# A change to a kernel

A Trainium2 kernel in Tile. Each change is traced through the code before it is run; then its result is given, and at the end why.

## The inputs

From the reference program:

~~~python
D_MODEL = 1024
BATCH = 1
SEQ = 256
DEPTH = 2
CHUNK = 64
N_MIXERS = 2
MIX_WIDTH = D_MODEL // 2
SGU_CHUNK = 128
SGU_HEADS = 4
SGU_HEAD_DIM = MIX_WIDTH // SGU_HEADS
CONV_WIDTH = 3
N_MEM = 256
XA_HEADS = 4
XA_HEAD_DIM = MIX_WIDTH // XA_HEADS
N_EXPERTS = 16
N_GROUPS = 4
GROUP_SIZE = N_EXPERTS // N_GROUPS
TOP_K = 2
D_EXPERT = D_MODEL // 2
N_A = (DEPTH + 1) // 2
N_B = DEPTH // 2
ALPHA = (2 * DEPTH) ** 0.25
BETA = (8 * DEPTH) ** -0.25
LN_EPS = 1e-5
GLA_HEADS = 4
GLA_DK = 64
GLA_DV = 128
GLA_GATE_RANK = 16
GLA_GATE_TEMP = 16.0
GLA_CHUNK = 64
DIFF_HEADS = 4
DIFF_DK = 64
DIFF_DV = 128
N_BUCKETS = 32
MAX_DISTANCE = 128
MLA_HEADS = 16
MLA_Q_LORA = 256
MLA_KV_LORA = 128
MLA_NOPE = 64
MLA_ROPE = 32
MLA_DV = 64
ROPE_THETA = 10000.0
D_FF = 2816
N_EXPERTS_2 = 8
Q_BLOCK = 128
DEEPNORM_ALPHA = (2 * DEPTH) ** 0.25
DEEPNORM_BETA = (8 * DEPTH) ** -0.25
N_EVEN = (DEPTH + 1) // 2
N_ODD = DEPTH // 2
EVEN_IN = sum(EVEN_IN_WIDTHS)
ODD_OUT = MLA_HEADS * MLA_DV
def setup_inputs(seed=0):
    out = dict(first_inputs(seed))
    for name, value in second_inputs(seed + 1).items():
        if name != "x":
            out[name + "_2"] = value
    return out
def setup_inputs(seed=0):
    import zlib
    import numpy as np
    out = dict(_drawn_inputs(seed))
    spreads = {}
    factors = {'sgu_ln_g': 3.819,
     'sgu_b': 3.033,
     'gla_gate_up_2': 2.756,
     'gla_gate_bias_2': 5.897,
     'gla_norm_gain_2': 8.0,
     'diff_norm_gain_2': 8.0,
     'mla_q_norm_gain_2': 8.0,
     'mla_kv_norm_gain_2': 8.0}
    for name, (base, spread) in spreads.items():
        noise = np.random.default_rng([zlib.crc32(name.encode()), seed]).standard_normal(out[name].shape)
        drawn = base * np.exp(spread * noise) if base else spread * noise
        out[name] = jnp.asarray(drawn.astype(out[name].dtype))
    for name, factor in factors.items():
        out[name] = (out[name] * factor).astype(out[name].dtype)
    return out
~~~

## The kernel

This version passes the check below. Parts that the changes do not touch are left out, as marked.

~~~python
from contextlib import ExitStack
import numpy as np
import concourse.bass as bass
import concourse.tile as tile
from concourse import mybir
from concourse._compat import with_exitstack
F32 = mybir.dt.float32
F32R = mybir.dt.float32r
BF = mybir.dt.bfloat16
I32 = mybir.dt.int32
AF = mybir.ActivationFunctionType
OP = mybir.AluOpType
AX = mybir.AxisListType
ET = mybir.EngineType
PSUM = bass.MemoryType.PSUM
DRAM = bass.MemoryType.DRAM
D = 1024
T = 256
# ... lines 19 to 33 left out
class Stream:
    def __init__(self, k, chunks, ahead=1, limit=None, pools=None):
        self.k, self.chunks, self.ahead = k, chunks, ahead and AHEAD
        self.p_raw, self.p_hl = pools or (k.p_raw, k.p_hl)
        self.small = pools is not None
        self.loaded, self.done, self.pos = 0, 0, 0
        self.raw, self.ready, self.room = [], [], {}
        self.limit = len(chunks) if limit is None else limit
    def load(self, upto, parts=1):
        k = self.k
        while self.loaded < min(upto, len(self.chunks)):
            src, halves, whole = self.chunks[self.loaded]
            if whole == "hl":
                raw = self.p_hl.tile([128, 1024 * halves], F32, name="whl", tag="whl")
            else:
                raw = self.p_raw.tile([128, 1024 * halves], F32, name="raw", tag="raw")
            src = src() if callable(src) else src
            n = 1024 * halves // parts
            for i in range(parts):
                k.nc.sync.dma_start(raw[:, half(i, n)], src[:, half(i, n)])
            self.raw.append((raw, halves, whole))
            self.loaded += 1
    def _split(self):
        k, nc = self.k, self.k.nc
        if self.small:
            src, halves, whole = self.chunks[self.done]
        else:
            self.load(self.done + 1)
            raw, halves, whole = self.raw.pop(0)
        room = self.room.pop(self.done, None)
        self.done += 1
        out = []
        for h in range(halves):
            if self.small:
                r = self.p_raw.tile([128, 1024], F32, name="raw", tag="raw")
                nc.sync.dma_start(r, src[:, half(h, 1024)])
            else:
                r = raw[:, half(h, 1024)]
# ... lines 72 to 74 left out
            hl = room[h] if room else self.p_hl.tile([128, 2, 1024], F32R, name="whl", tag="whl")
# ... lines 76 to 97 left out
    def tile(self, shape, dt, name, tag=None):
        if self.pool is not None and tag not in self.tags:
            return self.pool.tile(shape, dt, name=name, tag=tag)
        self.n += 1
        return self.k.p_ps.tile(shape, dt, name=name, tag=f"b{self.banks[self.n % len(self.banks)]}")
# ... lines 103 to 150 left out
class Kern:
    def __init__(self, ctx, tc, a, upto):
        self.ctx, self.tc, self.nc, self.a, self.upto = ctx, tc, tc.nc, a, upto
        nc = self.nc
        def pool(name, bufs, **kw):
            return ctx.enter_context(tc.tile_pool(name=name, bufs=bufs, **kw))
        self.p_c = pool("const", 1)
        self.p_raw = pool("raw", N_RAW)
        self.p_hl = pool("hl", N_HL)
        self.p_x = pool("x", 2)
        self.p_xt = pool("xt", 1)
        self.p_s = pool("small", 2)
        self.p_d = pool("dram", 1, space=DRAM)
        self.p_ps = pool("banks", 1, space=PSUM)
        self.region = None
    def consts(self):
        nc, a = self.nc, self.a
        c = self.c = self.p_c.tile([128, C_N], F32, name="consts")
        nc.sync.dma_start(c, a["consts"])
        self.par = self.p_c.tile([128, P_N], F32, name="par")
        nc.sync.dma_start(self.par, a["par"])
        self.ident = c[:, C_ID:C_ID + 128]
        self.ones = c[:, C_ONES:C_ONES + 128]
        self.iota = c[:, C_IOTA:C_IOTA + 128]
# ... lines 175 to 180 stand in the diff
    def order(self, on):
        if on:
            self.region = self.tc.manual_schedule(engines={ET.DVE})
            self.region.__enter__()
        elif self.region is not None:
            self.region.__exit__(None, None, None)
            self.region = None
    def split(self, hi, lo, src):
        self.nc.scalar.activation(hi, src, AF.Copy)
        self.nc.vector.tensor_tensor(lo, src, hi, op=OP.subtract)
    def mm(self, out, lhsT, rhs, start, stop):
        self.nc.tensor.matmul(out, lhsT, rhs, start=start, stop=stop, skip_group_check=True)
    def mm3(self, out, pairs, start=True, stop=True):
        n = len(pairs)
        for i, ((sh, sl), (mh, ml)) in enumerate(pairs):
            self.mm(out, sh, mh, start and i == 0, False)
            self.mm(out, sh, ml, False, False)
            self.mm(out, sl, mh, False, stop and i == n - 1)
    def pair(self, out, jobs, start=True, stop=True):
# ... lines 200 to 209 left out
        s = half(t)
        self.mm3(ps, [((xh[:, k, s], xl[:, k, s]), w[k]) for k in (order or range(len(w)))])
    def lin_b(self, w, xt, ps, nb=2):
        xh, xl = xt
        for b in range(nb):
            s = half(b)
            self.mm3(ps[:, b, :], [((wh[:, s], wl[:, s]), (xh[:, k, :], xl[:, k, :]))
                                   for k, (wh, wl) in enumerate(w)])
    def new_xt(self):
        xh = self.p_xt.tile([128, 8, 256], F32R, name="xh", tag="xh")
        xl = self.p_xt.tile([128, 8, 256], F32R, name="xl", tag="xl")
        return xh, xl
    def xt_room(self, h):
        return self.p_xt.tile([128, 2, 1024], F32R, name=f"room{h}", tag="xh" if h == 0 else "xl")
    def load_act(self, src, xt, stream=None):
        raw = self.p_raw.tile([128, 8, 256], F32, name="xraw", tag="raw")
        for q in range(4):
            s = half(q, 2)
            self.nc.sync.dma_start(raw[:, s], src[:, s])
# ... lines 229 to 245 stand in the diff
        v = self.p_s.tile([128, n], F32, name="rqv")
        nc.vector.tensor_scalar(v, var, mul, eps, op0=OP.mult, op1=OP.add)
        g = self.p_s.tile([128, n], I32, name="rqg")
        nc.vector.tensor_scalar(g, v.bitcast(I32), 1, None, op0=OP.logical_shift_right)
        nc.vector.tensor_scalar(g, g, -1.0, float(0x5f3759df), op0=OP.mult, op1=OP.add)
        y = g.bitcast(F32)
        t = self.p_s.tile([128, n], F32, name="rqt")
        for i in range(3):
            nc.vector.tensor_tensor(t, y, y, op=OP.mult)
            nc.vector.scalar_tensor_tensor(t, t, -0.5, v, op0=OP.mult, op1=OP.mult)
            nc.vector.scalar_tensor_tensor(out if i == 2 else y, t, 1.5, y, op0=OP.add, op1=OP.mult)
    def ln_rs(self, st):
        nc = self.nc
        new = lambda name, dt=F32: self.p_s.tile([128, 1], dt, name=name)
        mv = self.p_s.tile([128, 2], F32, name="bnmv")
        v, g, y, t, rs = new("lnv"), new("lng", I32), new("lny"), new("lnt"), new("lnrs")
        stt, ts = nc.vector.scalar_tensor_tensor, nc.vector.tensor_scalar
        g0 = g.bitcast(F32)
# ... lines 264 to 282 left out
    def ln_pieces(self, pre, src, ms, gb, xt, pp):
        nc = self.nc
        held = {}
        def first(t, q):
            s = half(q, 256)
            nc.vector.scalar_tensor_tensor(pre[:, t, s], src(t, q), ms[t][0], gb[0][:, s], op0=OP.subtract, op1=OP.mult)
        def second(t, q):
            s = half(q, 256)
            nc.vector.scalar_tensor_tensor(pre[:, t, s], pre[:, t, s], ms[t][1], gb[1][:, s], op0=OP.mult, op1=OP.add)
# ... lines 292 to 309 left out
    def out_proj(self, stream, cat, x, pp, ln, room, begin, order=None):
        nc = self.nc
        gb = self.load_ln(ln)
        pre = self.p_x.tile([128, 2, D], F32, name="pre", tag="x")
# ... lines 314 to 320 left out
        stream.room[stream.pos + 3] = [room(h) for h in range(2)]
# ... lines 322 to 329 left out
        first, steps, turn, rest = self.ln_pieces(pre, lambda t, q: pre[:, t, half(q, 256)], ms, gb, xt, pp)
# ... lines 331 to 349 left out
    def ln_banks(self, pre, src, gb, pp, begin=None, add=None):
# ... lines 351 to 354 left out
        def first(t, q):
            s = half(q, 256)
            nc.vector.scalar_tensor_tensor(pre[:, t, s], src(t, q // 2)[:, half(q % 2, 256)], ms[t][0], gb[0][:, s], op0=OP.subtract, op1=OP.mult)
        def second(t, q):
            s = half(q, 256)
            nc.vector.scalar_tensor_tensor(pre[:, t, s], pre[:, t, s], ms[t][1], gb[1][:, s], op0=OP.mult, op1=OP.add)
        def stats(t):
            for c in range(2):
                if add is not None:
                    add(t, c)
                nc.vector.bn_stats(st[:, t, c, :], src(t, c))
# ... lines 366 to 374 left out
        xf = self.p_raw.tile([128, 8, 256], F32, name="xf", tag="raw")
# ... lines 376 to 394 left out
    def softmax(self, pool, src, scale):
        nc = self.nc
        nm = self.p_s.tile([128, 2], F32, name="nm")
        nc.vector.tensor_reduce(nm, src, axis=AX.X, op=OP.max, negate=True)
# ... lines 399 to 402 left out
        for j in range(2):
            nc.scalar.activation(p[:, j, :], src[:, j, :], AF.Exp, bias=nm[:, j:j + 1], scale=scale,
# ... lines 405 to 451 left out
    def proj(self, stream, xt, pp, form, dst, j, func=AF.Copy):
# ... lines 453 to 462 left out
    def mixer_a(self, stream, x, xt, mt, kv, load_x, begin, pool, pp):
        nc, a = self.nc, self.a
        v = self.p_c.tile([128, 2, 512], F32, name="v", tag="lnb")
        qu = self.p_x.tile([128, 2, 4, 256], F32, name="qu", tag="x")
        qT, uT = qu[:, 0], qu[:, 1]
        gbb = self.p_c.tile([128, 2, 512], F32, name="sgugb", tag="lng")
# ... lines 469 to 475 left out
        self.consts()
        src = a["sgu_gb"]
        nc.sync.dma_start(gbb, bass.AP(tensor=src.tensor, offset=src.offset, ap=[[0, 128], [512, 2], [1, 512]]))
# ... lines 479 to 509 left out
        for h in range(4):
            if h % 2 == 0:
                mixed.append(pp.tile([128, 2, 256], F32, name="mix", tag="at"))
            for t in range(2):
                o = mixed[-1][:, h % 2, half(t)]
                self.mm(o, v[:, t, half(h)], wT[:, h, :], True, False)
                self.mm(o, self.ones[0:1, :], bs[:, half(h)], False, True)
# ... lines 517 to 523 left out
    def mixer_b(self, stream, x, xt, kv, began, begin, pool, pp):
# ... lines 525 to 527 left out
        z = {"q": z[:, 0], "cg": z[:, 1],
             **{nm: self.p_c.tile([128, 4, 256], F32, name="z" + nm, tag=t) for nm, t in (("xt", "lng"), ("bg", "lnb"))}}
# ... lines 530 to 576 left out
    def logits(self, stream, xt, pool, pp, n, tag, between=None):
# ... lines 578 to 589 left out
    def first_max(self, pool, vals, desc, shp, tagp):
# ... lines 591 to 598 left out
        oh = pool.tile(shp, F32, name=tagp + "o")
        nc.vector.tensor_tensor(oh, vals, bc(m), op=OP.is_equal)
        nc.vector.tensor_tensor(oh, oh, d, op=OP.mult)
        k = pool.tile(shp[:-1], F32, name=tagp + "k")
        nc.vector.tensor_reduce(k, oh, axis=AX.X, op=OP.max)
        nc.vector.tensor_tensor(oh, oh, bc(k), op=OP.is_equal)
        return m, oh
# ... lines 606 to 610 left out
        st, on = self.bf[:, 0:128], self.bf[:, 128:256]
# ... lines 612 to 628 left out
    def token_split(self, x):
        h = self.p_xt.tile([128, 2, D], F32R, name="xth", tag="xh")
        lo = self.p_xt.tile([128, 2, D], F32R, name="xtl", tag="xl")
# ... lines 632 to 636 left out
    def slot_rows(self, pool, pp, pm, cb, e, idx, tag="mm", scr=("slscr", 1), bufs=2):
# ... lines 638 to 681 left out
    def dense1(self, stream, xt, wt, e, acc, pool, pg, py, began=None):
# ... lines 683 to 708 left out
    def moe1(self, layer, stream, x, xt, fill, began, begin):
        nc, tc = self.nc, self.tc
        pre = self.p_x.tile([128, 2, D], F32, name="pre", tag="x")
        e0 = 1 if fill is None else 0
        with ExitStack() as st:
            pool = st.enter_context(tc.tile_pool(name=f"moe{layer}", bufs=1))
            with ExitStack() as st2:
# ... lines 716 to 718 left out
                lg = self.logits(stream, xt, self.p_c, pp, E1, "lng", None if began is None else lambda: began.mul(xt, 1, (0,)))
# ... lines 720 to 725 left out
                else:
                    dp = st2.enter_context(tc.tile_pool(name=f"d{layer}", bufs=1))
                    pg = st2.enter_context(tc.tile_pool(name=f"dg{layer}", bufs=4, space=PSUM))
# ... lines 729 to 731 left out
            acc = st.enter_context(tc.tile_pool(name=f"acc{layer}", bufs=1, space=PSUM))
            ya = [[acc.tile([128, 512], F32, name=f"ya{t}{h}") for h in range(2)] for t in range(2)]
            bank = lambda t, c: ya[t][c]
            with ExitStack() as st2:
                w2 = st2.enter_context(tc.tile_pool(name=f"moew{layer}", bufs=2))
# ... lines 737 to 739 left out
                def gather(es):
                    n = len(es)
                    S = w2.tile([128, 2, 4, CAP1], F32R, name="S", tag="S", bufs=1)
# ... lines 743 to 745 left out
                    xs = w2.tile([128, 8, 4, CAP1], F32, name="xe", tag="xe")
                    for i, e in enumerate(es):
                        xe[e] = xs[:, :, i]
                    for k in range(8):
                        ps = pp.tile([128, 4, CAP1], F32, name="gps", tag="mm")
                        for i, src in enumerate((xth, xtl)):
                            for t in range(2):
                                self.mm(ps[:, :n], src[:, t, half(k)], S[:, t, :n], i == t == 0, i == t == 1)
# ... lines 754 to 757 left out
                def gate_up(e):
                    if e % 4 == e0 % 4:
                        gather(groups[(e - e0) // 4])
                    slots[e] = self.slot_rows(w2, pp, pm, cb, e, self.c[:, C_CIDX:C_CIDX + 1])
# ... lines 762 to 765 left out
                    h = w2.tile([128, 256], F32, name="h", tag="h")
# ... lines 767 to 769 left out
                def hidden(e, h):
                    ps = pp.tile([128, 2, 2, CAP1], F32, name="tr", tag="mm")
                    for j in range(2):
                        nc.tensor.transpose(ps[:, j].rearrange("p c s -> p (c s)"), h[:, half(j)], self.ident)
                    hs[e] = w2.tile([128, 2, 2, CAP1], F32, name="hT", tag="hT")
                    nc.scalar.activation(hs[e], ps, AF.Copy)
                def down(e):
                    ps = pp.tile([128, 512], F32, name="yps", tag="mm")
                    w = zip(stream.get(512), stream.get(512, ahead=1 if e == E1 - 1 else None))
                    self.pair(ps, [(hs[e][:, k % 2, k // 2], a[0], b[0]) for k, (a, b) in enumerate(w)])
                    del hs[e]
                    ys[e] = self.slot_out(self.p_c, ("lng", "lnb"), ps, slots[e][1])
                def scatter(e):
                    for t in range(2):
                        for c in range(2):
                            if e == e0:
                                self.mm(ya[t][c], self.ident, pre[:, t, half(c, 512)], True, False)
                        for i in range(2):
                            for c in range(2):
                                r = half(c, 64)
# ... lines 790 to 797 stand in the diff
                        stream.prepare(3)
                    if e > e0:
                        down(e - 1)
                    if e < E1:
# ... lines 802 to 808 stand in the diff
            xt = self.ln_banks(pre, bank, gb, Banks(self, (0, 1)), begin)
        return pre, xt
    def turned(self, x, pg, tag):
        xt = self.new_xt()
        for t in range(2):
            for q in range(2):
                ps = pg.tile([128, 4, 128], F32, name="rT", tag=tag)
                for j in range(4):
                    self.nc.tensor.transpose(ps[:, j, :], x[:, t, half(4 * q + j)], self.ident)
                self.split(xt[0][:, half(q, 4), half(t)], xt[1][:, half(q, 4), half(t)], ps)
        return xt
    def left(self, pool, pm, cb, cap, n):
        w = pool.tile([128, 2, n], F32, name="left")
        self.nc.vector.tensor_scalar(w, pm, float(cap), None, op0=OP.is_ge)
        self.nc.vector.tensor_tensor(w, w, cb, op=OP.mult)
        return w
    def rest1(self, layer, bank, x, cb, pm, bigi, e0):
        nc, tc = self.nc, self.tc
        rv = nc.values_load(bigi[0:1, 0:1], engines=BRANCH, min_val=0, max_val=T)
        with tc.If(rv > CAP1):
            with ExitStack() as st:
                p1 = st.enter_context(tc.tile_pool(name=f"rest{layer}", bufs=1))
                pg, py = Banks(self, (0, 1)), Banks(self, (2, 3))
                pools = (st.enter_context(tc.tile_pool(name=f"rr{layer}", bufs=1)), st.enter_context(tc.tile_pool(name=f"rh{layer}", bufs=2)))
                wt = self.left(p1, pm, cb, CAP1, E1)
                xt = self.turned(x, pg, "rg")
                for e in range(e0, E1):
                    self.dense1(Stream(self, self.chunks1(layer, e), ahead=0, pools=pools), xt, wt, e, bank, p1, pg, py)
    def chunks1(self, layer, e, packed=False):
        i = (layer * E1 + e) * 6
        return [(self.a["w_moe1"][i + j], 2, packed) for j in ((0, 2, 1, 3, 4, 5) if packed else range(6))]
    def rel_bias(self, pool, h, pp):
        nc, a = self.nc, self.a
# ... lines 842 to 850 stand in the diff
        nc.vector.tensor_copy(rb, self.relt[:, h:h + 1].to_broadcast([32, 128]))
        ps = pp.tile([128, 512], F32, name="bps", tag="mm")
        nc.tensor.matmul(ps, rb, self.oh, start=True, stop=True)
        tb = pool.tile([128, 512], F32, name="tb", bufs=1)
        nc.scalar.activation(tb, ps, AF.Copy)
        nc.scalar.dma_start(self.bscr[h], tb)
    def rms(self, pool, pp, o, n, nb):
        nc = self.nc
        m = 4 // nb
        sq = pool.tile([128, 2, 256], F32, name="sq", tag="w", bufs=self.nw)
        sums = pp.tile([128, m, 2], F32, name="rmss", tag="at")
        for b in range(4):
            if b == 2:
                sq = pool.tile([128, 2, 256], F32, name="sq", tag="w", bufs=self.nw)
            nc.vector.tensor_tensor(sq[:, b % 2], o[:, b], o[:, b], op=OP.mult)
            for t in range(2):
                self.mm(sums[:, b // nb, t:t + 1], sq[:, b % 2, half(t)], self.ones[:, 0:1], b % nb == 0, b % nb == nb - 1)
        rs = self.p_s.tile([128, m, 2], F32, name="rmr")
        self.rsqrt(rs.rearrange("p a b -> p (a b)"), sums.rearrange("p a b -> p (a b)"), 1.0 / n, 1e-6)
        return rs
    def spread(self, ps, rs, i):
        for t in range(2):
            self.nc.tensor.transpose(ps[:, half(t)], rs[:, i, t:t + 1].to_broadcast([128, 128]), self.ident)
    def even(self, stream, x, xt, began, begin, pool, pp):
# ... lines 875 to 882 stand in the diff
        og, od = big[:, 0], big[:, 1]
        aT = pool.tile([64, 256], F32, name="aT")
        nc.vector.memset(aT, 1.0)
        qT = pool.tile([128, 2, 256], F32, name="qgT")
        kT = pool.tile([128, 2, 256], F32, name="kgT")
        two = [self.p_raw.tile([128, 2, 1024], F32, name=f"room{i}", tag="raw") for i in range(2)]
        vg, vd = two[0][:, 0].rearrange("p (t f) -> p t f", t=2), two[0][:, 1].rearrange("p (t f) -> p t f", t=2)
        qd = two[1][:, 0].rearrange("p (b n) -> p b n", b=4)
        qk = two[1][:, 1].rearrange("p (i b n) -> p i b n", i=2, b=2)
        kd = self.p_c.tile([128, 4, 256], F32, name="kd", tag="lng")
        gg = self.p_c.tile([128, 4, 256], F32, name="gg", tag="lnb")
        la, Eb, qdec, kneg, kdec = {}, {}, {}, {}, {}
        st = {}
        def lam():
            lp = pool.tile([64, 2], F32, name="lp")
            nc.vector.tensor_tensor(lp, dlam[:, 0:4:2], dlam[:, 1:4:2], op=OP.mult)
            ps = pp.tile([128, 2], F32, name="lps", tag="at")
            nc.tensor.matmul(ps, self.ones[0:64, :], lp, start=True, stop=True)
            le = pool.tile([128, 2], F32, name="le")
# ... lines 902 to 912 left out
        def gates():
            ps, tmp = [], [w(), w()]
            for d in range(2):
                ps.append(pp.tile([128, 2, 256], F32, name="glps", tag="at"))
                for t in range(2):
                    nc.tensor.matmul(ps[d][:, t, :], aT[32 * d:32 * d + 17, half(t)], gup[32 * d:32 * d + 17, :], start=True, stop=True)
                nc.scalar.activation(tmp[d], ps[d], AF.Abs)
                nc.scalar.activation(tmp[d], tmp[d], AF.Exp, scale=-1.0)
            for d in range(2):
                nc.scalar.activation(tmp[d], tmp[d], AF.Ln, bias=1.0)
# ... lines 923 to 973 left out
        at = {}
# ... lines 975 to 979 left out
                    nc.tensor.matmul(ps[:, d, t, :], kneg[d][r, b, half(t)], qdec[d][r, b, half(t)], start=True, stop=True)
            at[h] = pool.tile([128, 2, 2, 128], F32, name="attn", tag="w", bufs=self.nw)
            nc.vector.tensor_tensor(at[h], ps, msk[:, :, None, :].to_broadcast([128, 2, 2, 128]), op=OP.mult)
        def gla_out(h):
            b, r = h // 2, half(h % 2, 64)
            ps = pp.tile([128, 256], F32, name="ogps", tag="at")
            for t in range(2):
                jobs = [(ps[:, half(t)], vg[:, t, half(h)], at[h][:, d, t, :]) for d in range(2)]
                for d in range(2):
                    for ck in (2 * t, 2 * t + 1):
                        i = ck - 1 if d == 0 else 2 - ck
                        if i >= 0:
                            jobs.append((ps[:, half(ck, 64)], state[d][b][r, i, :], qdec[d][r, b, half(ck, 64)]))
                for n, (o, l, m) in enumerate(jobs):
                    self.mm(o, l, m, n == 0, n == len(jobs) - 1)
            nc.scalar.activation(og[:, h, :], ps, AF.Copy)
            del at[h]
        ats = {}
        def diff_attn(h):
# ... lines 999 to 1005 stand in the diff
                for m in range(2):
                    r = half(m, 64)
                    self.mm(sps[m][:, q, :], qd[r, h, half(q)], kd[r, h, :], True, True)
            for m in range(2):
                s = w()
                nc.vector.scalar_tensor_tensor(s, sps[m], 0.125, bias, op0=OP.mult, op1=OP.add)
                p, r2 = self.softmax(pool, s, 1.0)
                ps.append(p)
                rs.append(r2)
            nc.vector.tensor_scalar(rs[1], rs[1], st["nlam"], None, op0=OP.mult)
            for q in range(2):
                nc.vector.tensor_scalar(ps[0][:, q, :], ps[0][:, q, :], rs[0][:, q:q + 1], None, op0=OP.mult)
                nc.vector.scalar_tensor_tensor(ps[0][:, q, :], ps[1][:, q, :], rs[1][:, q:q + 1], ps[0][:, q, :], op0=OP.mult, op1=OP.add)
            ats[h] = ps[0]
        def diff_turn(h):
            ats[h] = self.turn(pool, pp, ats[h])
        def diff_out(h):
            po = pp.tile([128, 256], F32, name="dops", tag="at")
# ... lines 1024 to 1087 left out
        return self.out_proj(stream, cat, x, pp, 4, lambda h: self.p_raw.tile([128, 2, 1024], F32R, name="room", tag="raw"), begin)
# ... lines 1089 to 1108 left out
        nc.scalar.activation(h, g[0], AF.Silu)
        nc.vector.tensor_tensor(h, h, g[1], op=OP.mult)
        self.split(hh, hl, h)
        return hh, hl
    def dense_down(self, w, h, ya, start, stop):
        for t in range(2):
            for c in range(2):
                cs = half(c, 512)
                self.mm3(ya[t][c], [((h[0][:, k, half(t)], h[1][:, k, half(t)]), (w[k][0][:, cs], w[k][1][:, cs])) for k in range(2)],
                         start=start, stop=stop)
    def swiglu(self, stream, xt, pool, pg, py, began=None):
        ya = [[py.tile([128, 512], F32, name=f"fy{t}{h}") for h in range(2)] for t in range(2)]
        pend = None
        for s in range(NSL):
            h = self.gate_up(stream, xt, pool, pg, began if s == 0 else None)
            if pend is not None:
                self.dense_down(stream.get(1024), pend, ya, s == 1, False)
            pend = h
        self.dense_down(stream.get(1024), pend, ya, False, True)
# ... lines 1128 to 1140 stand in the diff
        return pre, xt
# ... lines 1142 to 1149 stand in the diff
        kr = pool.tile([128, 256], F32, name="kr")
        hi = pool.tile([128, 3, 256], F32R, name="cqh")
        lo = pool.tile([128, 3, 256], F32R, name="cql")
        def norm(dst, src, n):
            sums = self.p_s.tile([128, 2], F32, name="rmss")
            sq = pool.tile([128, 2, 256], F32, name="sq", tag="w", bufs=self.nw)
            for t in range(2):
                nc.scalar.activation(sq[:, t, :n], src[:, t], AF.Square, accum_out=sums[:, t:t + 1])
            rs = self.p_s.tile([128, 2], F32, name="rmr2")
            self.rsqrt(rs, sums, 1.0 / n, 1e-6)
            for t in range(2):
                nc.scalar.activation(dst[:, t], src[:, t], AF.Copy, scale=rs[:, t:t + 1])
        def turn(src):
            ps = pp.tile([128, 256], F32, name="cT", tag="at")
            for t in range(2):
                nc.tensor.transpose(ps[:, half(t)], src[:, t], self.ident)
            return ps
        def apply(i, gain):
            ps = turn(cat[:, :, i])
# ... lines 1169 to 1175 left out
        nc.vector.tensor_tensor(kr[64:128, :], ps[64:128, :], cs[64:128, :], op=OP.mult)
# ... lines 1177 to 1179 left out
        qh = [self.p_x.tile([128, 8, 256], F32, name="oq0", tag="x"), self.p_raw.tile([128, 8, 256], F32, name="oq1", tag="raw")]
        kT = pool.tile([128, 16, 256], F32, name="okT", tag="okT")
        v = [self.p_c.tile([128, 1024], F32, name=f"ov{t}", tag=t) for t in ("lng", "lnb")]
# ... lines 1183 to 1215 left out
        def queries(i, w, j):
# ... lines 1217 to 1219 left out
            nc.vector.tensor_tensor(qh[i][:, half(j, 2), :], ps, cs[:, None, :].to_broadcast([128, 2, 256]), op=OP.mult)
# ... lines 1221 to 1233 left out
        room = pool.tile([128, 2, 2, 1024], F32R, name="room", tag="okT")
        return self.out_proj(stream, catT, x, pp, 6, lambda h: room[:, h], begin)
# ... lines 1236 to 1258 left out
    def ranks2(self, pool, pm, cb, cnt):
# ... lines 1260 to 1279 left out
        for name, src in (("pms", pm), ("cbs", cb)):
            o = pool.tile([128, 2, n], F32, name=name)
            nc.vector.tensor_tensor(tmp, perm[:, None].to_broadcast(sh), src[:, :, None, 1:].to_broadcast(sh), op=OP.mult)
# ... lines 1283 to 1295 left out
        at = [light + (len(jobs) - light - 4) * i // n for i in range(n)]
        out = [(None, s) for s in range(DENSE2)]
        for i, j in enumerate(jobs):
            out += [(None, DENSE2 + at.index(i))] if i in at else []
            out.append(j)
        return out
    def chunks2(self, jobs):
        w = self.a["w_moe2"]
        def chunk(r, j):
            if r is None:
                return w[0, j], 2, False
            if callable(r):
                return w[r(), j], 2, False
            return (lambda: w[bass.ds(self.order2[r], 1), j].rearrange("o p f -> (o p) f")), 2, r >= HEAVY
        c = []
        for i, (r, s) in enumerate(jobs):
            c += [chunk(r, 2 * s), chunk(r, 2 * s + 1)]
            if i:
                c.append(chunk(jobs[i - 1][0], 2 * NSL + jobs[i - 1][1]))
        c.append(chunk(jobs[-1][0], 2 * NSL + jobs[-1][1]))
# ... lines 1316 to 1322 stand in the diff
            with ExitStack() as st2:
                w2 = st2.enter_context(tc.tile_pool(name="m2w", bufs=2))
                p0 = st2.enter_context(tc.tile_pool(name="m2y0", bufs=1, space=PSUM))
                pg, early = Banks(self, (0, 1)), Banks(self, (0, 1))
                lg = self.logits(stream, xt, w2, early, E2, "fh")
                cb, pm, cnt = self.route2(pool, early, lg)
                pms, cbs, cap, over = self.ranks2(pool, pm, cb, cnt)
                for t in range(2):
                    nc.vector.tensor_scalar(pre[:, t], x[:, t], ALPHA, None, op0=OP.mult)
                y0 = [[p0.tile([128, 512], F32, name=f"fy{t}{h}") for h in range(2)] for t in range(2)]
                xe, sel, slots, ys = {}, {}, {}, {}
                ii = self.c[:, C_II:C_II + CAP1]
                size = lambda r: CAP2 if r < HEAVY else CAP1
                def up(r, s):
                    if r is None:
                        return self.gate_up(stream, xt, w2, pg, began if s == 0 else None)
                    ps = pg.tile([128, 2, 256], F32, name="sgu", tag="fgu")
                    h = w2.tile([128, 2, 256], F32, name="sh", tag="fh")[:, 0]
                    if r < HEAVY:
# ... lines 1342 to 1354 left out
                def hid(r, s, h):
                    if r is None:
                        return h
                    if r < HEAVY:
# ... lines 1359 to 1361 left out
                        hh = w2.tile([128, 2, 128], F32R, name="shh", tag="fhh")
                        hl = w2.tile([128, 2, 128], F32R, name="shl", tag="fhl")
# ... lines 1364 to 1369 left out
                    hT = w2.tile([128, 2, CAP1], F32, name="lhT", tag="fhh")
                    nc.scalar.activation(hT, ps, AF.Copy)
                    return hT
                def down(r, s, h):
# ... lines 1374 to 1385 left out
                    cs = [half(c, 512) for c in range(2)]
                    if r < HEAVY:
                        for c in range(2):
                            self.mm3(ys[r][c], [((h[0][:, k, :], h[1][:, k, :]), (w[k][0][:, cs[c]], w[k][1][:, cs[c]])) for k in range(2)],
                                     start=start, stop=stop)
                    else:
                        self.pair(ys[r][0], [(h[:, k], w[k][0][:, cs[0]], w[k][0][:, cs[1]]) for k in range(2)], start, stop)
                    if stop:
                        ys[r] = [self.slot_out(w2, (f"syh{c}", f"syl{c}"), y, slots[r][1]) for c, y in enumerate(ys[r])]
                def select(r):
                    n = size(r)
                    sel[r] = w2.tile([128, 2, n], F32, name="sel", tag="sel", bufs=1)
                    for t in range(2):
                        nc.vector.tensor_scalar(sel[r][:, t], self.iota[:, :n], pms[:, t, r:r + 1], None, op0=OP.is_equal)
                    t = w2.tile([128, 8, 2, CAP2], F32R, name="xe", tag="xe")
# ... lines 1401 to 1407 left out
                            self.mm(ps[:, k], x[:, t, half(m * q + k)], sel[r][:, t], t == 0, t == 1)
                    v = xe[r][:, half(q, m)]
                    if r < HEAVY:
                        self.split(v[:, :, 0], v[:, :, 1], ps)
                    else:
                        nc.scalar.activation(v, ps, AF.Copy)
                def rows(r):
                    idx = C_PIDX if r < HEAVY else C_CIDX
                    slots[r] = self.slot_rows(w2, pg, pms, cbs, r, self.c[:, idx:idx + 1], "fgu", ("fh", 2), 1)
                def scatter(r, t, c):
                    ps = pg.tile([128, 512], F32, name="scps", tag="fgu")
                    rows, y = (slice(0, 128), ys[r][c]) if r < HEAVY else (half(c, 64), ys[r][0])
                    for i in range(2):
                        self.mm(ps, slots[r][0][rows, half(t)], y[i][rows, :], i == 0, i == 1)
                    v = pre[:, t, half(c, 512)]
                    nc.vector.tensor_tensor(v, v, ps, op=OP.add)
                pend = None
                for r, s in self.jobs2():
                    if r == 0 and s == 0:
                        select(0)
                        for q in range(2):
                            gather(0, q)
                    h = up(r, s)
                    if r and 1 <= s < 5:
                        scatter(r - 1, (s - 1) // 2, (s - 1) % 2)
                    if r is not None and r < E2 - 2:
                        if s == 5:
                            select(r + 1)
                        if s in (7, 8) and (r + 1 < HEAVY or s == 7):
                            gather(r + 1, s - 7)
                    if r is not None and s == 6:
                        rows(r)
                    if pend is not None:
# ... lines 1441 to 1446 stand in the diff
            self.rest2(pre, x, cb, pm, cap, over, pool)
        self.ln_banks(pre, lambda t, c: pre[:, t, half(c, 512)], gb, None)
        self.order(False)
        for t in range(2):
            for h in range(2):
                nc.sync.dma_start(out[t][:, half(h, 512)], pre[:, t, half(h, 512)])
    def rest2(self, pre, x, cb, pm, cap, over, pool):
        nc, tc = self.nc, self.tc
        rv = nc.values_load(over[0:1, 0:1], engines=BRANCH, min_val=0, max_val=T)
        with tc.If(rv > 0):
            with ExitStack() as st:
                p1 = st.enter_context(tc.tile_pool(name="rest2", bufs=2))
                pg = Banks(self, (0, 1, 2, 3))
                py = st.enter_context(tc.tile_pool(name="ry2", bufs=1, space=PSUM))
                wt = p1.tile([128, 2, E2], F32, name="left")
                for t in range(2):
                    nc.vector.tensor_tensor(wt[:, t, 1:], pm[:, t, 1:], cap, op=OP.is_ge)
                    nc.vector.tensor_tensor(wt[:, t, 1:], wt[:, t, 1:], cb[:, t, 1:], op=OP.mult)
                xt = self.turned(x, pg, "fgu")
# ... lines 1466 to 1472 left out
    def run(self, out):
# ... lines 1474 to 1482 left out
        def pipe1(layer, e0):
            c = []
            for e in range(e0, E1 + 1):
                c += self.chunks1(layer, e, True)[:4] if e < E1 else []
                c += self.chunks1(layer, e - 1, True)[4:] if e > e0 else []
            return c
        def spread(c):
            n = N_RAW + N_HL
            return [(src, halves, "hl" if i % n >= N_RAW and i < len(c) - N_HL else "raw") for i, (src, halves, whole) in enumerate(c)]
# ... lines 1492 to 1519 left out
        with ExitStack() as st:
# ... lines 1521 to 1523 left out
            x = self.p_x.tile([128, 2, D], F32, name="x0", tag="x")
            load_x = lambda: nc.sync.dma_start(x, a["x"])
            mt = tuple(self.p_raw.tile([128, 8, 256], F32R, name=nm, tag="raw") for nm in ("memh", "meml"))
# ... lines 1527 to 1571 left out
def _downs(d):
    return [_chunk(d[s:s + 256], 0, D) for s in range(0, F2, 256)]
def _constants():
    p = np.arange(128)
    j, i = p[:, None], p[None, :]
    same = j // 64 == i // 64
    c = np.zeros((128, C_N), np.float32)
    c[:, C_ID:C_ID + 128] = j == i
    c[:, C_FT:C_FT + 128] = same & (j <= i)
    c[:, C_BT:C_BT + 128] = same & (j >= i)
    c[:, C_FX:C_FX + 128] = same & (j > i)
    c[:, C_BX:C_BX + 128] = same & (j < i)
    c[:, C_ST:C_ST + 128] = j < i
    c[:, C_IOTA:C_IOTA + 128] = i
    c[:, C_ONES:C_ONES + 128] = 1
    c[:, C_ROLL:C_ROLL + 128] = (j % 32 == i % 32) & (j >= 64) & (i >= 64)
    c[:, C_II:C_II + 64] = (j % 64) == np.arange(64)[None, :]
    c[:, C_CIDX] = p % 64
    c[:, C_PIDX] = p
    c[:, C_DESC4:C_DESC4 + 4] = np.arange(4, 0, -1)
    c[:, C_DESC8:C_DESC8 + 8] = np.arange(8, 0, -1)
    rel = np.arange(512) - 255
    n = np.abs(rel)
    large = 7 + sum((n >= t).astype(np.int64) for t in (8, 12, 16, 23, 32, 46, 64, 91))
    bucket = np.where(rel > 0, 16, 0) + np.where(n < 8, n, large)
    oh = (np.arange(32)[:, None] == bucket[None, :]).astype(np.float32)
# ... lines 1598 to 1610 stand in the diff
    a["xT"], a["memT"] = fm(x), fm(f["mem"][0])
    a["lnp"] = np.concatenate([np.stack([f["ln1_g"][l], f["ln1_b"][l], f["ln2_g"][l], f["ln2_b"][l]]) for l in range(2)]
                              + [np.stack([f["ln_gain_2"][l, s], f["ln_bias_2"][l, s]]) for l in range(2) for s in range(2)])
    a["sgu_gb"] = np.stack([f["sgu_ln_g"][0], f["sgu_ln_b"][0]])
    a["sguT"] = f["sgu_w"][0].transpose(2, 0, 1)
    a["sgub"] = f["sgu_b"][0].reshape(1, 512)
    lam = np.zeros((128, 4), np.float32)
    lam[0:64] = f["diff_lambda_2"][0].T
    a["par"] = np.concatenate([f["gla_norm_gain_2"].reshape(128, 1), f["diff_norm_gain_2"].reshape(128, 1),
                               f["mla_q_norm_gain_2"][0].reshape(2, 128).T, f["mla_kv_norm_gain_2"].reshape(128, 1),
                               f["conv_w"][0].reshape(3, 4, 128).transpose(2, 1, 0).reshape(128, 12), lam], axis=1)
    a["rb"] = f["router_b"].reshape(1, E1)
    gup = np.zeros((64, 256), np.float32)
# ... lines 1624 to 1630 stand in the diff
        out[:, :w.shape[1]] = w
        return _chunk(out, 0, n)
    wa, wb = f["w_in_a"][0], f["w_in_b"][0]
    half = [pad(f["router_w"]), pad(f["router_w"])]
    dense = _chunks(wa[:, 1024:], 256) + _chunks(f["w_kv"][0], 256) + _chunks(wa[:, 512:1024], 256) + _chunks(wa[:, 0:512], 256)
    dense += _chunks(f["w_out"][0], 256) + _chunks(f["w_kv"][1], 256)
    dense += _chunks(wb[:, 1536:], 256) + _chunks(wb[:, 512:1024], 256) + _chunks(wb[:, 1024:1536], 256) + _chunks(wb[:, 0:512], 256)
    dense += _chunks(f["w_out"][1], 256)
    we = f["even_w_in_2"][0]
    alr = np.zeros((D, 128), np.float32)
    alr[:, 0:16], alr[:, 32:48] = we[:, 1536:1552], we[:, 1552:1568]
    half.append(_chunk(alr, 0, 128))
    for c0 in (512, 768, 256, 0, 1568, 2080, 1824, 2336, 2592, 2848, 1024, 1280):
        dense.append(_chunk(we, c0, c0 + 256))
    dense += _chunks(f["even_w_out_2"][0], 256)
    wo = f["odd_w_in_2"][0]
    ck = np.zeros((D, 256), np.float32)
    ck[:, 0:128] = wo[:, 256:384]
    ck[:, 192:224] = wo[:, 384:416]
# ... lines 1650 to 1653 left out
    kn = np.zeros((128, 16, 128), np.float32)
# ... lines 1655 to 1657 left out
    uq = np.concatenate([uq, uq[:, :, 80:96], uq[:, :, 64:80]], axis=2).reshape(256, 2048)
# ... lines 1659 to 1661 left out
    a["w_dense"], a["w_half"] = np.stack(dense), np.stack(half)
# ... lines 1663 to 1665 left out
    a["w_moe1"] = np.stack([c for l in range(2) for e in range(E1) for c in expert(l, e)])
    a["w_ffn"] = np.stack(_gate_up(f["ffn_w_gate_2"][0], f["ffn_w_up_2"][0]) + _downs(f["ffn_w_down_2"][0]))
    a["w_moe2"] = np.stack([np.stack(_gate_up(f["moe_w_gate_2"][0, e], f["moe_w_up_2"][0, e]) + _downs(f["moe_w_down_2"][0, e]))
                            for e in range(E2)])
    return {k: np.ascontiguousarray(v) for k, v in a.items()}
def kernel(**inputs):
# ... lines 1672 to 1678 left out
    out = nc.dram_tensor("out_0_dram", (2, 128, D), F32, kind="ExternalOutput").ap()
# ... lines 1680 to 1682 left out
    return r.results[0]["out_0_dram"].reshape(1, T, D)
~~~

## The check

Each version is built for the chip and then run in the instruction-level simulator with its race detector on. The run must end, and the outputs must be finite and agree with the reference within bounds. A version can fail by a data race, a semaphore race, a deadlock, NaN or inf, wrong values, a read of memory that it has not written, or a refusal by the build. The simulator fills memory that was never written with NaN and refuses most reads of bytes that still belong to an earlier tile. Tile gives a tile its slot at its first write; tiles of one tag take their slots in the order in which the code first writes them, while other ready work may be reordered; a deadlock over slots is found when the kernel is built. The race detector takes semaphore waits and drains, with what follows from them, as order. Queue order serves between TensorE's matmuls and transposes, except in the row-tile case below; on another engine it does not order a compute instruction's write after an earlier compute instruction's read, whatever the distance. It also counts as data races, when nothing orders them, two engines on one PSUM bank and 32-partition quadrant, reads included; two matmuls from different row tiles of one tiling mode into one bank and quadrant; and two Pool instructions in which different Q7 cores both read or both write the same 16 partitions, the cores being counted from each operand's start partition. A wait on an engine's compute instruction covers its earlier compute instructions. Most reads of SBUF or PSUM bytes last written under another tensor's name are refused, padding included.

## Change 1, to the kernel above

~~~diff
--- before.py
+++ after.py
@@ -175,6 +175,8 @@
         self.bf = self.p_c.tile([128, 256], BF, name="bfconst")
         nc.vector.tensor_copy(self.bf[:, 0:128], c[:, C_ST:C_ST + 128])
         nc.vector.memset(self.bf[:, 128:256], 1.0)
+        self.gc = self.p_c.tile([128, 256], F32, name="gupcs")
+        nc.sync.dma_start(self.gc, a["gc"])
         self.rbb = self.p_c.tile([128, E1], F32, name="rbb")
         src = a["rb"]
         nc.sync.dma_start(self.rbb, bass.AP(tensor=src.tensor, offset=src.offset, ap=[[0, 128], [1, E1]]))
@@ -229,17 +231,11 @@
             if stream is not None and q == 0:
                 stream.load(1, 2)
             self.split(xt[0][:, s], xt[1][:, s], raw[:, s])
-    def load_ln(self, i, room=False):
-        if room:
-            gb = self.p_raw.tile([128, 2, D], F32, name="lngb", tag="raw")
-            g, b = gb[:, 0], gb[:, 1]
-        else:
-            g = self.p_c.tile([128, D], F32, name="lng", tag="lng")
-            b = self.p_c.tile([128, D], F32, name="lnb", tag="lnb")
+    def load_ln(self, i):
+        gb = self.p_raw.tile([128, 2, D], F32, name="lngb", tag="raw")
         src = self.a["lnp"]
-        for t, r in ((g, 2 * i), (b, 2 * i + 1)):
-            self.nc.sync.dma_start(t, bass.AP(tensor=src.tensor, offset=src.offset + r * D, ap=[[0, 128], [1, D]]))
-        return g, b
+        self.nc.sync.dma_start(gb, bass.AP(tensor=src.tensor, offset=src.offset + 2 * i * D, ap=[[0, 128], [D, 2], [1, D]]))
+        return gb[:, 0], gb[:, 1]
     def rsqrt(self, out, var, mul, eps):
         nc = self.nc
         n = var.shape[-1]
@@ -790,8 +786,8 @@
                                 self.mm(ya[t][c], slots[e][0][r, half(t)], ys[e][i][r, :], False, e == E1 - 1 and i == 1)
                     del slots[e], ys[e]
                 for e in range(e0, E1 + 1):
-                    if layer == 1 and e in (2, 5, 6, 7, 8):
-                        self.rel_bias(w2, max(e - 4, 0), pp)
+                    if layer == 1 and e in (1, 6, 7, 8, 9):
+                        self.rel_bias(w2, max(e - 5, 0), pp)
                     h = gate_up(e) if e < E1 else None
                     if e == E1:
                         begin.allow()
@@ -802,7 +798,7 @@
                         hidden(e, h)
                     if e == E1:
                         begin.load()
-                        gb = self.load_ln(2 * layer + 1, True)
+                        gb = self.load_ln(2 * layer + 1)
                     if e > e0:
                         scatter(e - 1)
             self.rest1(layer, bank, x, cb, pm, bigi, e0)
@@ -842,9 +838,9 @@
         if h == 0:
             self.bscr = self.p_d.tile([4, 128, 512], F32, name="bscr")
             self.relt = pool.tile([32, 4], F32, name="relt", bufs=1)
-            nc.scalar.dma_start(self.relt, a["relt"])
+            nc.sync.dma_start(self.relt, a["relt"])
             self.oh = pool.tile([32, 512], F32, name="oh", bufs=1)
-            nc.scalar.dma_start(self.oh, a["oh"])
+            nc.sync.dma_start(self.oh, a["oh"])
             return
         h -= 1
         rb = pool.tile([32, 128], F32, name="relb", bufs=1)
@@ -875,8 +871,7 @@
         nc, a, c = self.nc, self.a, self.c
         def w():
             return pool.tile([128, 2, 256], F32, name="w", tag="w", bufs=self.nw)
-        gup = pool.tile([64, 256], F32, name="gup")
-        nc.sync.dma_start(gup, a["gup"])
+        gup = self.gc[0:64]
         glag, diffg = (self.par[:, i:i + 1] for i in (P_GLA, P_DIFF))
         dlam = self.par[0:64, P_LAM:P_LAM + 4]
         big = self.p_x.tile([128, 2, 4, 256], F32, name="ogod", tag="x")
@@ -999,7 +994,7 @@
             bias = pool.tile([128, 2, 256], F32, name="bias", tag="bias", bufs=2)
             for q in range(2):
                 s = self.bscr[h]
-                nc.sync.dma_start(bias[:, q, :], bass.AP(tensor=s.tensor, offset=s.offset + 255 - 128 * q, ap=[[511, 128], [1, 256]]))
+                nc.scalar.dma_start(bias[:, q, :], bass.AP(tensor=s.tensor, offset=s.offset + 255 - 128 * q, ap=[[511, 128], [1, 256]]))
             ps, rs = [], []
             sps = [pp.tile([128, 2, 256], F32, name="dsps", tag="at") for m in range(2)]
             for q in range(2):
@@ -1128,13 +1123,13 @@
         return ya
     def ffn(self, stream, x, xt, began, begin, ln):
         nc, tc = self.nc, self.tc
-        gb = self.load_ln(ln)
         pre = self.p_x.tile([128, 2, D], F32, name="pre", tag="x")
         with ExitStack() as st:
             pool = st.enter_context(tc.tile_pool(name="ffn", bufs=2))
             py = st.enter_context(tc.tile_pool(name="ffny", bufs=1, space=PSUM))
             ya = self.swiglu(stream, xt, pool, Banks(self, (0, 1, 2, 3)), py, began)
             begin.load()
+            gb = self.load_ln(ln)
             part = lambda t, c: pre[:, t, half(c, 512)]
             xt = self.ln_banks(pre, part, gb, Banks(self, (0, 1)), begin, lambda t, c: nc.vector.scalar_tensor_tensor(
                 part(t, c), x[:, t, half(c, 512)], ALPHA, ya[t][c], op0=OP.mult, op1=OP.add))
@@ -1142,8 +1137,8 @@
     def odd(self, stream, x, xt, began, begin, pool, pp):
         nc, a, c = self.nc, self.a, self.c
         qg, kvg = self.par[:, P_Q:P_Q + 2], self.par[:, P_KV:P_KV + 1]
-        cs = pool.tile([128, 256], F32, name="cs")
-        nc.sync.dma_start(cs, a["cs"])
+        cs = self.gc
+        nc.gpsimd.memset(cs[0:64], 1.0)
         self.order(False)
         ckv, cq = began.ps
         cat = pool.tile([128, 2, 3, 128], F32, name="cqkv")
@@ -1316,7 +1311,6 @@
         return c
     def moe2(self, stream, x, xt, began, ln, out):
         nc, tc = self.nc, self.tc
-        gb = self.load_ln(ln)
         pre = self.p_x.tile([128, 2, D], F32, name="pre", tag="x")
         with ExitStack() as st:
             pool = st.enter_context(tc.tile_pool(name="m2", bufs=1))
@@ -1441,6 +1435,7 @@
                         down(*pend)
                     pend = (r, s, hid(r, s, h))
                 down(*pend)
+                gb = self.load_ln(ln)
                 for t in range(2):
                     for c in range(2):
                         scatter(E2 - 2, t, c)
@@ -1598,13 +1593,13 @@
     inv = 10000.0 ** (-np.arange(16, dtype=np.float32) / np.float32(16))
     ang = np.arange(T, dtype=np.float32)[None, :] * inv.astype(np.float32)[:, None]
     cos, sin = np.cos(ang).astype(np.float32), np.sin(ang).astype(np.float32)
-    cs = np.concatenate([np.ones((64, T), np.float32), cos, cos, -sin, sin])
+    cs = np.concatenate([cos, cos, -sin, sin])
     return c, oh, cs
 def _layout(i):
     f = {k: np.asarray(v) for k, v in i.items()}
     a = {}
     c, oh, cs = _constants()
-    a["consts"], a["oh"], a["cs"] = c, oh, cs
+    a["consts"], a["oh"] = c, oh
     fm = lambda x: x.T.reshape(8, 128, T).transpose(1, 0, 2)
     x = f["x"][0]
     a["x"] = x.reshape(2, 128, D).transpose(1, 0, 2)
@@ -1624,7 +1619,7 @@
     for d in range(2):
         gup[32 * d:32 * d + 16] = f["gla_gate_up_2"][0, d]
         gup[32 * d + 16] = f["gla_gate_bias_2"][0, d]
-    a["gup"] = gup
+    a["gc"] = np.concatenate([gup, cs])
     a["relt"] = f["rel_bias_table_2"]
     def pad(w, n=128):
         out = np.zeros((D, n), np.float32)
~~~

### Trace

1. Hunks in order.
- `consts`: new `gc` tile [128,256] F32 in `p_c`, sync DMA from `a["gc"]`.
- `load_ln`: always one [128,2,D] tile of tag `raw`, one DMA in place of two.
- `moe1`: `rel_bias` at e = 1, 6..9, argument `max(e - 5, 0)`; the call of `load_ln` loses its flag.
- `rel_bias`: `relt` and `oh` loads move from scalar to sync.
- `even`: `gup = self.gc[0:64]`, its DMA removed.
- `diff_attn`: bias DMAs move from sync to scalar.
- `ffn`: `load_ln` moves behind `begin.load()`.
- `odd`: `cs = self.gc`, Pool memset of rows 0:64, DMA removed.
- `moe2`: `load_ln` moves behind `down(*pend)`.
- Host: `cs` loses its 64 rows of ones; `a["gc"]` is `gup` over `cs`.

2. Shape and contents of `gc`. `gup` is `np.zeros((64, 256), np.float32)`. `cs` is now cos, cos, -sin, sin, each (16, 256), so 64 rows. The concatenation is (128, 256) float32 and matches the tile. Rows 64..127 hold what rows 64..127 of the old `cs` held. Between `c, oh, cs = _constants()` and the new line, the printed code does not rebind `cs`. The lines of `kernel` that declare inputs are left out. No printed use of `a["cs"]` or `a["gup"]` remains.

3. Does `gates` still read the right rows? It reads `gup[32 * d:32 * d + 17, :]`, rows 0..16 and 32..48, against `aT` on the same partitions. The slice starts at partition 0, so row groups are unchanged. `self.consts()` runs in `mixer_a`, long before `even`, and the DMA writes all 128 rows under the name `gupcs`.

4. Rows 0:64 in `odd`. `nc.gpsimd.memset(cs[0:64], 1.0)` writes SBUF, which Pool may do; only PSUM is closed to it. The earlier readers are the PE matmuls of `gates`, on another engine; the write comes later in code on the same tile, so the tile's access history gives a write-after-read wait. Later, `queries` multiplies by `cs[:, None, :]` over 128 partitions: rows 0..63 come from the memset, 64..127 from the DMA, both in one tile. Could the Vector read pass the memset? It is a cross-engine read-after-write on the same tile, so Tile emits a semaphore. The manual region names `engines={ET.DVE}` only, so the Pool instruction is not pinned by it. One memset from partition 0 touches cores 0 to 3 on their own partitions. `gup` is not read after this point, and the program has a single even and a single odd layer of this half.

5. `kr[64:128]`, `ps[64:128]` and `cs[64:128]` still begin at partition 64. Values are unchanged there.

6. `load_ln` addresses. The offset is 2·i·D and the source pattern is [0,128],[D,2],[1,D]. For i = 1 that is rows 2 and 3, `ln2_g` and `ln2_b`; for i = 4 rows 8 and 9, `ln_gain_2` and `ln_bias_2` of layer 0, site 0. The old loop took rows 2i and 2i+1. The tile has 8192 bytes per partition, equal to a raw chunk of 2 halves, so the tag does not grow. The zero step is in the source, where a broadcast is allowed.

7. Slots of `raw`: can the added tile close a cycle? In `out_proj`, `gb` is requested first, before the rooms and before later stream pieces. Earlier stream chunks release their slots when `_split` has read them, and that does not depend on `gb`. So `gb` gets a slot. From then on it holds one until the layer norm ends. In `even`, `two` (vg, vd, qd, qk) feeds attention whose work precedes the projection, so those two slots return without `gb`. Then `gb`, two room tiles and the chunks in flight share the tag. A cycle would need chunks loaded ahead plus `gb` to leave fewer than two slots for the rooms. `N_RAW`, `AHEAD` and the loading lines of `out_proj` are left out, so this count cannot be formed; it remains the open risk, not a finding.

8. The same in mixer A. `memh` and `meml` hold two slots, and `gb` now adds a third through its `out_proj`. Rooms there may come from `xt_room`, tags `xh` and `xl`; that call is left out. Again no printed line closes a cycle.

9. `ffn`: order is now `begin.load()`, `gb`, then `xf` inside `ln_banks`. `moe1` already has this order: `begin.load()`, `load_ln(..., True)` in `raw`, then `ln_banks` with `xf`. All of this phase's own chunks are consumed by the last `dense_down(stream.get(1024), pend, ya, False, True)`. The demand has the same shape, given equal depth of the two `begin` objects, whose class is not printed. The first read of `gb` is in `ln_banks`, after the call.

10. `moe2`: `down(*pend)` takes the last chunks, so raw slots drain. `gb` is first written outside the `tc.If` of `rest2` and read by `ln_banks` after it. The variable exists on every path, since the assignment is unconditional. Whether `rest2` streams through `p_raw` is left out; a stream with `ahead=0` would need one free slot at a time.

11. `rel_bias` indices. e = 1 gives 0, and e = 6, 7, 8, 9 give 1, 2, 3, 4, so h-1 covers 0..3 once each. `e0` is 1 or 0, so e = 1 lies in `range(e0, E1 + 1)`. `relt`, `oh` and `bscr` are made at e = 1 and read from e = 6 on, all in `w2` with `bufs=1`. The four `bps` tiles are each drained by an ACT copy before the next consumer in code, so moving them by one trip adds no holder.

12. `relt` and `oh` on sync: they wait for space from closed pools. The work that frees this space depends on stream loads earlier in code. No loop appears.

13. Bias reads on scalar. `self.bscr[h]` was written by a scalar DMA; the reads now share that queue. Two DMAs on one queue are not ordered by it, as the Trainium skill says under "DMA: Bandwidth & Descriptors". The order must come from the completion semaphore. `bscr` is a Tile DRAM tile, and the read pattern keeps `s.tensor`, as it did on sync, so the read-after-write edge is recorded and DMA completion has its own logical processors rather than the issuing queue's clock. The operand itself is unchanged.

14. Can ACT block itself there? Tag `bias` has 2 slots. The DMA for h = 2 waits for Vector reads of bias h = 0, which need `sps` matmuls of head 0 and nothing later on ACT. Head 3 waits for head 1 in the same manner. No cycle.

15. Space: `p_c` grows by 1024 bytes throughout; `even` and `odd` each give 1024 back. The MoE phases carry 1 KiB extra, and their total cannot be formed from what is printed. Tags `lng` and `lnb` keep other 4 KiB users such as `kd` and `gg`.

16. Weighing: values, shapes, indices and orders close. Open are the hidden slot count of `raw` in the `even` projection, which would surface at build as a deadlock, and 1 KiB of space. The riskiest new access is the memset over `gup` rows, closed by the shared `gc` tile's tracked reads. The forecast is a pass, with a slot deadlock as the main alternative.

Verdict before the run: it passes the check (chance of passing: 74 in 100).

### Result

The version deadlocked.

~~~text
DeadlockException: Deadlock detected!
Tile raw_28076 (needed by I-28029, BassTileConditionalBlock from kernel.py::1451) is waiting for a slot of tag 'raw' (without tag= or offset=, a tile's tag is its name) of pool 'raw' (bufs=9); only 1 of that tag's slots is held (by lngb_27996), but this control-flow block can't start until as many are free as its body uses.
If the tiles on a line above must be live at the same time, raise bufs= for their tag or give some of them another tag.
  line 1675, in kernel: with tile.TileContext(nc) as tc:
~~~

## Trying a fix

`lngb_27996` is the tile of `load_ln`, which the change puts in tag `raw` on every path. It holds one of 9 slots. I-28029 is the conditional block of `rest2`, and `raw_28076` is a tile its body needs; the name is the one a `Stream` gives its chunks. This block starts only when as many slots are free as its body uses. One holder leaves 8, so the body uses all 9. The added `gb = self.load_ln(ln)` behind `down(*pend)` stands before `rest2`, while `ln_banks` reads `gb` only after it: neither can yield. Step 10 counted one slot at a time. The repair tried here keeps `gb` out of `raw` until the block ends, so the load moves behind `rest2`. In `moe1` the held `gb` is older, and `rest1` passes its streams other pools.

~~~diff
--- before.py
+++ after.py
@@ -1436,9 +1436,9 @@
                     pend = (r, s, hid(r, s, h))
                 down(*pend)
-                gb = self.load_ln(ln)
                 for t in range(2):
                     for c in range(2):
                         scatter(E2 - 2, t, c)
             self.rest2(pre, x, cb, pm, cap, over, pool)
+        gb = self.load_ln(ln)
         self.ln_banks(pre, lambda t, c: pre[:, t, half(c, 512)], gb, None)
         self.order(False)
~~~

No `raw` tile of `load_ln` is now alive when the block of `rest2` asks for its 9 slots, and the block returns them before `gb` is written. `ln_banks` still reads `gb` after its load, on the same tile. No space is added. The message names only this wait, so the `even` projection likely has its slots. What remains is a fault in the simulated run, such as the shared `gc` tile or the moved bias reads, which the build failure could hide. Chance of passing: 87 in 100.

The patched version passed the check.

The run confirms that the build finishes and the outputs hold once `gb` is loaded behind `rest2`; the patched version was not run on a chip. The patch cures the fault for the check and keeps the change's raw tile. The load now stands in the code after the last scatters and the block. Another place is the old one, tags `lng` and `lnb` of `p_c`; the branch of `load_ln` that the change removed would have to come back for this call.

## Why change 1 failed

A control-flow block whose body uses no tile that already holds a slot of a tag can't start until as many slots of that tag are free as its body uses, as the message states. A tile of the same tag that is written before the block and last read after it can therefore block it for good. Before the change, `moe2` called `self.load_ln(ln)` with `room=False`, which took tags `lng` and `lnb` of `p_c`, so no layer-norm row held a raw slot across `rest2`.

On a chip. The build stops while the instructions are being ordered, so no program exists and nothing reaches a chip.

The trace in hindsight. Step 10 stood at the fault and passed it with "a stream with `ahead=0` would need one free slot at a time". That treats the body of the `If` like straight-line code, where slots return piece by piece. The step saw that `gb` is written before the `tc.If` and read after it, but never asked what such a hold does to the block.

The printed contrast is with `rest1`, whose streams get the `rr` and `rh` pools. The printed lines of `rest2` open only `rest2` and `ry2`, and a `Stream` without `pools` falls back on `k.p_raw`. The lines of `rest2` that build its stream are left out, but the message shows that the body uses raw slots.

Step 16 placed the slot risk in the `even` projection. The patched version still uses a raw `lngb` in `out_proj` and passes. Step 11 is also wrong that `bscr` is in `w2`: it is `self.p_d.tile(...)`.

To carry over. When a change, by a new tag or a new place in the code, leaves a tile first written before a control-flow block such as a `tc.If`, not used in its body and last used after it, count the slots of that tag that the whole body uses against `bufs` less the slots held across it by such tiles.
